# A change to a kernel

A Trainium2 kernel in raw Bass. Each change is traced through the code before it is run; then its result is given, and at the end why.

## The inputs

From the reference program:

~~~python
D_MODEL = 1024
BATCH = 1
SEQ = 256
DEPTH = 1
N_HEADS_ATTN = 8
HEAD_DIM = 64
ROPE_DIM = HEAD_DIM // 4
ROPE_THETA = 500000.0
N_HEADS_IDX = 8
IDX_DIM = 64
TOPK_MAX = 256
Q_BLOCK = 128
N_POOL_GROUPS = 4
POOL_GROUP_DIM = 64
POOL_WINDOWS = (2, 4, 8, 16)
N_MEM = 256
N_HEADS_MEM = 4
N_BRANCHES = 3
N_EXPERTS = 32
TOP_K = 4
D_EXPERT = D_MODEL
SWIGLU_ALPHA = 1.702
SWIGLU_LIMIT = 7.0
MOE_BLOCK = 128
EPS = 1e-6
ATTN_W = N_HEADS_ATTN * HEAD_DIM
POOL_W = N_POOL_GROUPS * POOL_GROUP_DIM
MEM_W = N_HEADS_MEM * HEAD_DIM
IDXQ_W = N_HEADS_IDX * IDX_DIM
IN_SPLITS = (ATTN_W, ATTN_W, ATTN_W, IDXQ_W, IDX_DIM, N_HEADS_IDX, POOL_W, MEM_W)
IN_W = sum(IN_SPLITS)
kernel_name = "hybrid_dsa_pool_memory_moe_block"
_drawn_inputs = setup_inputs
def setup_inputs(seed: int = 0) -> dict:
    key = jax.random.key(seed)
    ks = jax.random.split(key, 24)
    f32 = jnp.float32
    L = DEPTH
    def nrm(k, shape, fan_in):
        return jax.random.normal(k, shape, f32) * (fan_in ** -0.5)
    def gain(k, shape):
        return 1.0 + 0.05 * jax.random.normal(k, shape, f32)
    def bias(k, shape, s=0.02):
        return s * jax.random.normal(k, shape, f32)
    return {
        "x": jax.random.normal(ks[0], (BATCH, SEQ, D_MODEL), f32),
        "mem": jax.random.normal(ks[1], (BATCH, N_MEM, D_MODEL), f32),
        "norm_mix_g": gain(ks[2], (L, D_MODEL)),
        "w_in": nrm(ks[3], (L, D_MODEL, IN_W), D_MODEL),
        "w_gate": nrm(ks[4], (L, D_MODEL, N_BRANCHES * D_MODEL), D_MODEL),
        "b_gate": bias(ks[5], (L, N_BRANCHES * D_MODEL)),
        "w_proj_attn": nrm(ks[6], (L, ATTN_W, D_MODEL), ATTN_W),
        "w_proj_pool": nrm(ks[7], (L, POOL_W, D_MODEL), POOL_W),
        "w_proj_mem": nrm(ks[8], (L, MEM_W, D_MODEL), MEM_W),
        "pool_w_group": nrm(ks[9], (L, N_POOL_GROUPS, POOL_GROUP_DIM, POOL_GROUP_DIM), POOL_GROUP_DIM),
        "pool_scale": gain(ks[10], (L, POOL_W)),
        "mem_norm_g": gain(ks[11], (L, D_MODEL)),
        "w_mem_kv": nrm(ks[12], (L, D_MODEL, 2 * MEM_W), D_MODEL),
        "w_out": nrm(ks[13], (L, D_MODEL, D_MODEL), D_MODEL),
        "norm_ffn_g": gain(ks[14], (L, D_MODEL)),
        "w_router": nrm(ks[15], (L, D_MODEL, N_EXPERTS), D_MODEL),
        "b_router": bias(ks[16], (L, N_EXPERTS), 0.01),
        "w_up": nrm(ks[17], (L, N_EXPERTS, D_MODEL, 2 * D_EXPERT), D_MODEL),
        "b_up": bias(ks[18], (L, N_EXPERTS, 2 * D_EXPERT)),
        "w_down": nrm(ks[19], (L, N_EXPERTS, D_EXPERT, D_MODEL), D_EXPERT),
        "b_down": bias(ks[20], (L, N_EXPERTS, D_MODEL)),
        "norm_final_g": gain(ks[21], (D_MODEL,)),
    }
def setup_inputs(seed=0):
    import zlib
    import numpy as np
    out = dict(_drawn_inputs(seed))
    spreads = {}
    factors = {'b_gate': 3.714, 'mem_norm_g': 3.436, 'b_up': 5.587, 'b_down': 6.378}
    for name, (base, spread) in spreads.items():
        noise = np.random.default_rng([zlib.crc32(name.encode()), seed]).standard_normal(out[name].shape)
        drawn = base * np.exp(spread * noise) if base else spread * noise
        out[name] = __import__('jax').numpy.asarray(drawn.astype(out[name].dtype))
    for name, factor in factors.items():
        out[name] = (out[name] * factor).astype(out[name].dtype)
    return out
~~~

## The kernel

This version passes the check below. Parts that the changes do not touch are left out, as marked.

~~~python
from contextlib import ExitStack
import concourse.bass as bass
from concourse import mybir
F32 = mybir.dt.float32
BF16 = mybir.dt.bfloat16
F32R = mybir.dt.float32r
I32 = mybir.dt.int32
ALU = mybir.AluOpType
ACT = mybir.ActivationFunctionType
AX = mybir.AxisListType
P = 128
S = 256
B = S // P
D = 1024
KC = D // P
M = 256
HEADS = 8
IHEADS = 8
# ... lines 19 to 21 left out
HD = 64
# ... lines 23 to 25 left out
G = 4
# ... lines 27 to 37 left out
C_Q, C_K, C_V, C_IQ, C_IK, C_IW, C_U, C_QM = 0, 512, 1024, 1536, 2048, 2112, 2120, 2376
IN_W = 2632
A_W = C_QM - C_IK
GB = 2 * KC + 2
N_CONST = 9
RING_SLOTS = 4
# ... lines 44 to 50 left out
RING_W = DOWN0 + DOWN_SLOTS * DOWN_W
# ... lines 52 to 63 left out
UNITS = [(name, "rows", j) for name in ("A", "IQ", "Q", "K", "V") for j in range(KC // 2)]
# ... lines 65 to 68 left out
P_UNIT = UNITS.index(("P", "cols", 0))
O_UNIT = UNITS.index(("O0", "rows", 0))
# ... lines 71 to 73 left out
UNIT_SLOTS = 3
UNIT_W = 1024
def psum_jobs():
    jobs = [("gains", "dve")]
# ... lines 78 to 101 stand in the diff
    jobs += [(("x2T", 0, 0), "act"), (("x2T", 1, 0), "act")]
    jobs += [(("out", 0, 1), "dve"), (("out", 1, 1), "dve")]
    jobs += [(("x2T", 0, 1), "act"), (("x2T", 1, 1), "act"), ("logits", "dve")]
    jobs += [("pos", "dve"), ("total", "dve")]
    return jobs
# ... lines 107 to 110 left out
EMPTIED = {}
for _o in ("act", "dve"):
    for _n, _name in enumerate([j for j, o in JOBS if o == _o]):
        EMPTIED[_name] = _n + 1
# ... lines 115 to 122 left out
def unit_read(u):
    name, kind, j = UNITS[u]
    if name in ("O0", "O1"):
        hf = int(name[1])
# ... lines 127 to 136 left out
def hybrid_layer_kernel(nc, x, mem, w_in, w_gate, w_proj_attn, w_proj_pool, w_proj_mem, gains, pool_w_group,
# ... lines 138 to 140 left out
    with ctx:
        def sb(name, shape, dt=F32):
            return ctx.enter_context(nc.sbuf_tensor(name, shape, dt))
        def sem(name):
            return ctx.enter_context(nc.semaphore(name))
        ring_at = nc.sbuf_base + (-nc.sbuf_base) % 32
        ring = sb("ring", [P, RING_W])
# ... lines 148 to 151 left out
        h_s = sb("h_s", [P, B, D])
        xn_at = nc.sbuf_base + (-nc.sbuf_base) % 32
        xn_area = sb("xn_area", [P, B, D])
# ... lines 155 to 161 left out
        mem_s = at("mem_s", [P, B, D], mem_at)
# ... lines 163 to 173 left out
        memT = at("memT", [P, KC, M], memT_at)
# ... lines 175 to 182 left out
        pT_s = sb("pT_s", [P, 2, 2 * S])
        wg_s = sb("wg_s", [P, G // 2, HD])
        br_s = sb("br_s", [P, B, NE])
        ident = sb("ident", [P, P])
        iota = sb("iota", [P, P])
        before = sb("before", [P, P])
        ones = sb("ones", [P, P])
        causal = sb("causal", [P, P])
        rope = sb("rope", [P, B, 2 * ROPE])
# ... lines 192 to 197 stand in the diff
        eps_s = sb("eps_s", [P, 1])
        warm = sb("warm", [P, 1])
        top8 = sb("top8", [P, 2, 8])
        sm = sb("sm", [P, 2, 8])
        rt = sb("rt", [P, B, 36])
        rt_m = sb("rt_m", [P, B, 36])
        rt8 = sb("rt8", [P, B, 8])
        sel = sb("sel", [P, B, NE])
        gex = sb("gex", [P, B, NE])
# ... lines 207 to 210 left out
        def view(area, start, *dims):
            n = 1
            for d in dims:
                n *= d
            flat = area[:].rearrange("p a b -> p (a b)") if len(area.shape) == 3 else area[:]
            flat = flat[:, start:start + n]
            if len(dims) == 2:
                return flat.rearrange("p (a b) -> p a b", a=dims[0])
            if len(dims) == 3:
                return flat.rearrange("p (a b c) -> p a b c", a=dims[0], b=dims[1])
            return flat
        iq_s = view(gate_area, 0, B, 512)
        q_s = view(gate_area, 1024, B, 512)
        k_s = view(gate_area, 2048, B, 512)
        iqT = view(gate_area, 3072, 4, S)
        pool_a = view(gate_area, 4096, B, G, S)
        gates = gate_area
        qmT = view(xn_area, 0, 2, S)
        kmT = view(xn_area, 512, 2, M)
# ... lines 230 to 233 left out
        v_s = view(vp_area, 0, B, HEADS * HD)
# ... lines 235 to 239 left out
        bias = view(ib_area, P + 2 * S, P + S)
# ... lines 241 to 248 left out
        out_lo = [at(f"out_lo{i}", [P, UNIT_W], where, F32R)
                  for i, where in enumerate((gm_at + 4 * UNIT_W, gm_at + 12 * UNIT_W, xT_at + 4 * (KC * S + UNIT_W)))]
        u_s = view(misc, 0, B, G * HD)
        ik_s = view(misc, 512, B, 2 * HD)
# ... lines 253 to 258 stand in the diff
        b_rows = view(mem_s, 0, 512 + 256)
        b_split = [view(mem_s, 768 + 384 * i, 384).bitcast(BF16) for i in range(3)]
        b_part = misc[:, :].bitcast(BF16)
        wr_s = rope_t[:, :, :, :].rearrange("p a h r -> p (a h r)").rearrange("p (k e) -> p k e", e=NE)
# ... lines 263 to 280 left out
        psum = ctx.enter_context(nc.psum_tensor("psum", [P, 8, 512], F32))
        got_x = [sem(f"got_x{b}") for b in range(B)]
        got_mem = sem("got_mem")
        got_gains = sem("got_gains")
        got_ident = sem("got_ident")
# ... lines 286 to 291 left out
        got_block = [sem(f"got_block{i}") for i in range(RING_SLOTS)]
        got_piece = [sem(f"got_piece{i}") for i in range(WSLOTS)]
        bank_filled = sem("bank_filled")
        act_emptied = sem("act_emptied")
        dve_emptied = sem("dve_emptied")
        merged_hi_ready = sem("merged_hi_ready")
# ... lines 298 to 303 stand in the diff
        xT_hi_ready = sem("xT_hi_ready")
        got_eps = sem("got_eps")
        inverse = sem("inverse")
        lin_ready = sem("lin_ready")
        squares = sem("squares")
        scaled = sem("scaled")
# ... lines 310 to 352 left out
        def unit_views(u):
            name, kind, j = UNITS[u]
            cols = {"A": A_W, "QM": 256, "P": D}.get(name, 512)
            w = ring_block(FRONT.index("PA" if name == "P" else name), cols)
            src = w[:, 2 * j:2 * j + 2, :] if kind == "rows" else w[:, :, j * P:(j + 1) * P]
# ... lines 358 to 363 left out
        def block_arrived(eng, name):
            n = FRONT.index(name)
            eng.wait_ge(got_block[n % RING_SLOTS], 16 * (n // RING_SLOTS + 1))
            return n
        def both_arrived(eng):
            block_arrived(eng, "PA")
            n = FRONT.index("PPM")
            eng.wait_ge(got_block[n % RING_SLOTS], 16 * (n // RING_SLOTS + 2))
        def bank(name):
            return psum[:, BANK[name], :]
        def rounds_of(eng):
# ... lines 375 to 385 stand in the diff
                   "O0": [(rows(w_out[0])[:, :, 0:512], 0)], "O1": [(rows(w_out[0])[:, :, 512:1024], 0)]}
            for g in range(6):
                src[f"G{g}"] = [(wgt[:, :, 512 * g:512 * (g + 1)], 0)]
            for n, name in enumerate(FRONT):
                if n >= RING_SLOTS:
                    before_it = FRONT[n - RING_SLOTS]
                    if before_it in LAST_SPLIT:
                        sp.wait_ge(lo_ready, LAST_SPLIT[before_it])
                    else:
                        sp.wait_ge(bank_filled, LAST_USE[before_it])
                for ap, at in src[name]:
                    k, cols = ap.shape[1], ap.shape[2]
                    s = (n % RING_SLOTS) * RS + at
                    dst = ring[:, s:s + k * cols].rearrange("p (k n) -> p k n", n=cols)
                    sp.dma_start(dst, ap).then_inc(got_block[n % RING_SLOTS], 16)
                if name == "A":
                    sp.dma_start(rope[:], rope_c.rearrange("(b p) c -> p b c", p=P)).then_inc(got_rope, 16)
                    sp.dma_start(mem_s[:], mem.rearrange("a (b p) d -> p (a b) d", p=P)).then_inc(got_mem, 16)
                if name == "K":
# ... lines 405 to 409 left out
                    for dst, s in consts:
                        sp.dma_start(dst, s).then_inc(got_const, 16)
            def load(e, n, slot):
# ... lines 413 to 416 left out
                sp.dma_start(wslot[slot], src_w).then_inc(got_piece[slot], 16)
# ... lines 418 to 422 left out
            sp.wait_ge(bias_split, 1)
            for i in range(3):
                for q in range(4):
                    rows_of, row = slice(NE * q, NE * (q + 1)), slice(NE * i, NE * (i + 1))
                    sp.dma_start(b_part[row, 512 * q:512 * q + 512], b_split[i][rows_of, 0:512]).then_inc(got_parts, 16)
                    sp.dma_start(b_part[row, UP_W + 256 * q:UP_W + 256 * q + 256], b_split[i][rows_of, 512:768])\
                      .then_inc(got_parts, 16)
            sp.wait_ge(bank_filled, FILLED["o", PAIRS - 1])
            load(1, 0, 6)
            sp.wait_ge(lo_ready, LAST_SPLIT["P"])
            load_over("PA")
            load_over("PPM")
            sp.wait_ge(got_parts, 24 * 16)
            sp.wait_ge(merged_lo_ready, KC)
            load(1, 1, 7)
            sp.wait_ge(lo_ready, LAST_SPLIT["O0"])
            load_over("O0")
            sp.wait_ge(unit_used, unit_read(O_UNIT + EARLY_O - 1)[1])
            for q in range(4, 6):
# ... lines 442 to 448 stand in the diff
            def load_group(g, first):
                e0, n_group = g
                for m in range(first, GROUP * PIECES):
                    sp.wait_ge(piece_used, n_group * (GROUP * PIECES) + PIECE_BEFORE[m] + 1)
                    load(e0 + m // PIECES, m % PIECES, SLOT_OF[m])
            load_group((0, 0), WSLOTS)
            with sp.Fori(1, NE // GROUP) as g:
                load_group((g * GROUP, g), 0)
            sp.wait_ge(route_done, 1)
# ... lines 458 to 462 left out
            for n in range(2 * B):
                b, cols = n // 2, slice(n % 2 * 512, n % 2 * 512 + 512)
                sp.wait_ge(g_final, n + 1)
                sp.dma_start(out[0, b * P:(b + 1) * P, cols], fin[:, b, cols]).then_inc(stored, 16)
            sp.wait_ge(stored, 16 * 2 * B)
        @block.gpsimd
        def _(pool):
            nc.gpsimd.memset(ones[:], 1.0).then_inc(ones_set, 1)
            for u in range(len(UNITS)):
                src, hi, lo = unit_views(u)
                pool.wait_ge(hi_ready, u + 1)
                nc.gpsimd.tensor_tensor(lo, src, hi.bitcast(F32), ALU.subtract).then_inc(lo_ready, 1)
        @block.scalar
        def _(act):
            own = [0]
            def link(ins):
                own[0] += 1
                ins.then_inc(act_own, 1)
                act.wait_ge(act_own, own[0])
            act.dma_start(ident[:], ident_c).then_inc(got_ident, 16)
            act.dma_start(graw[0:gains.shape[0], :], gains).then_inc(got_gains, 16)
            def squares_of(src, at, b, unused=None):
                return nc.scalar.activation(view(gate_area, 2048 + 1024 * b, D) if unused is None else unused, src[:, b, :],
                                            ACT.Square, accum_out=st[:, at + b:at + b + 1])
            def root(at):
                nc.scalar.activation(st[:, at + 4:at + 6], st[:, at:at + 2], ACT.Sqrt, bias=eps_s[:, 0:1],
                                     scale=1.0 / D).then_inc(squares, 1)
            def split(u):
# ... lines 491 to 513 stand in the diff
                for c in range(2):
# ... lines 515 to 571 stand in the diff
            for j in range(2):
                copy(("qT", j), qT[:, 2 * j:2 * j + 2, :], pair)
            for j in range(2):
# ... lines 575 to 586 stand in the diff
                    act.wait_ge(bank_filled, FILLED["pT", n - 2])
                for b in range(B):
                    if n < MHEADS:
                        src_ap, w = bank(("sc", n))[:, b * M:(b + 1) * M], M
                    else:
                        src_ap, w = lg_s[:, n % 2, b * P:P + b * S], P * (b + 1)
                    ins = nc.scalar.activation(p_s[:, n % 2, b * S:b * S + w], src_ap, ACT.Exp,
                                               bias=sm[:, n % 2, b:b + 1], scale=HD ** -0.5,
                                               accum_out=sm[:, n % 2, 2 + b:3 + b])
                    if n < MHEADS and b == B - 1:
                        ins.then_inc(act_emptied, 1)
                        act.wait_ge(act_emptied, EMPTIED["sc", n])
                        nc.scalar.copy(sm[:, n % 2, 6:7], sm[:, n % 2, 2:3]).then_inc(exp_ready, 1)
                    elif b == B - 1:
                        ins.then_inc(exp_ready, 1)
            def copy_pT(n):
# ... lines 603 to 605 left out
                if n < MHEADS:
                    nc.scalar.activation(pT_s[:, n % 2, :], t, ACT.Copy).then_inc(act_emptied, 1)
                else:
                    nc.scalar.activation(pT_s[:, n % 2, 0:S + P], t[:, 0:S + P], ACT.Copy).then_inc(act_emptied, 1)
            act.wait_ge(dve_emptied, EMPTIED["mix"])
# ... lines 611 to 635 left out
            def copy_x2T(b, hf):
                t = empty(("x2T", b, hf))
                nc.scalar.activation(x2T[:, 4 * hf:4 * hf + 4, b * P:(b + 1) * P],
                                     t.rearrange("p (k s) -> p k s", k=4), ACT.Copy).then_inc(act_emptied, 1)
# ... lines 640 to 642 left out
            act.wait_ge(dve_emptied, EMPTIED["out", 0, 1])
            link(squares_of(h_s, 16, 0, gf_bc))
            copy_x2T(0, 1)
            act.wait_ge(dve_emptied, EMPTIED["out", 1, 1])
# ... lines 647 to 655 left out
            def copy_gathered(i):
                act.wait_ge(gathered, i + 1)
                nc.scalar.activation(xe_s, psum[:, XE_BANK, :], ACT.Copy).then_inc(xe_copied, 1)
# ... lines 659 to 666 left out
            with act.Fori(0, rounds) as r:
                with act.Fori(0, NE // GROUP) as g:
                    for u in range(GROUP):
# ... lines 670 to 672 left out
                        nc.scalar.activation(sig, glu, ACT.Sigmoid, scale=ALPHA).then_inc(sig_ready, 1)
                        copy_gathered(i + 1)
                        act.wait_ge(put_turned, i + 1)
                        nc.scalar.activation(putT, psum[:, PUT_BANK, 0:B * P].rearrange("p (b c) -> p b c", b=B),
                                             ACT.Copy).then_inc(putT_ready, 1)
# ... lines 678 to 682 left out
                        nc.scalar.activation(y_s, psum[:, DOWN_BANK, :], ACT.Copy).then_inc(y_ready, 1)
            nc.scalar.activation(warm[:], eps_s[:], ACT.Sqrt)
            for b in range(B):
                act.wait_ge(added, 4 * NE * rounds + 2 * (b + 1))
                squares_of(h_s, 24, b).then_inc(last_squares, 1)
                act.wait_ge(last_squares, b + 1)
                nc.scalar.activation(st[:, 28 + b:29 + b], st[:, 24 + b:25 + b], ACT.Sqrt, bias=eps_s[:, 0:1],
                                     scale=1.0 / D).then_inc(squares, 1)
        @block.vector
        def _(dve):
            own = [0]
            def link(ins):
                own[0] += 1
                ins.then_inc(dve_own, 1)
                dve.wait_ge(dve_own, own[0])
            nc.vector.memset(eps_s[:], EPS).then_inc(got_eps, 1)
            def inverse_rms(at, count):
                dve.wait_ge(squares, count)
                nc.vector.reciprocal(st[:, at + 6:at + 8], st[:, at + 4:at + 6]).then_inc(inverse, 1)
                dve.wait_ge(inverse, count)
            def scale_rows(dst, src, at, count):
                inverse_rms(at, count)
                for b in range(B):
                    nc.vector.tensor_scalar(dst[:, b, :], src[:, b, :], st[:, at + 6 + b:at + 7 + b], None, ALU.mult)\
                      .then_inc(scaled, 1)
            def empty(name):
                dve.wait_ge(bank_filled, FILLED[name])
# ... lines 710 to 716 stand in the diff
                for c in range(2):
                    k = 2 * j + c
                    ins = nc.vector.scalar_tensor_tensor(out=xT_lo[:, k, :], in0=t[:, c * S:(c + 1) * S],
# ... lines 720 to 736 stand in the diff
                cc = rope[:, b:b + 1, 0:ROPE].to_broadcast([P, heads, ROPE])
                s1 = rope[:, b:b + 1, ROPE:ROPE + HALF].to_broadcast([P, heads, HALF])
                s2 = rope[:, b:b + 1, ROPE + HALF:2 * ROPE].to_broadcast([P, heads, HALF])
                c, s = rope_t[:, 0, 0:heads, :], rope_t[:, 1, 0:heads, :]
                nc.vector.tensor_tensor(c, v[:, :, 0:ROPE], cc, ALU.mult)
                nc.vector.tensor_tensor(s[:, :, 0:HALF], v[:, :, HALF:ROPE], s1, ALU.mult)
                link(nc.vector.tensor_tensor(s[:, :, HALF:ROPE], v[:, :, 0:HALF], s2, ALU.mult))
                nc.vector.tensor_tensor(v[:, :, 0:ROPE], c, s, ALU.add).then_inc(roped, 1)
                rotated[0] += 1
                dve.wait_ge(roped, rotated[0])
            dve.wait_ge(got_rope, 16)
            for b in range(B):
                rotate(ik_s, b, 2)
            for b in range(B):
                dve.wait_ge(act_emptied, EMPTIED["IQ", b])
                rotate(iq_s, b, HEADS)
            for j in range(4):
                t = empty(("memT", j))
                for c in range(2):
                    k = 2 * j + c
# ... lines 757 to 768 stand in the diff
                    cols = slice(b * P, P + b * S)
                    if h == 0:
                        ins = nc.vector.tensor_scalar(idx[:, cols], relu_s[:, h % 2, cols], iw_s[:, b, h:h + 1], None,
                                                      ALU.mult)
                    else:
                        ins = nc.vector.scalar_tensor_tensor(out=idx[:, cols], in0=relu_s[:, h % 2, cols],
                                                             scalar=iw_s[:, b, h:h + 1], in1=idx[:, cols],
                                                             op0=ALU.mult, op1=ALU.add)
                ins.then_inc(relu_used, 1)
                dve.wait_ge(relu_used, h + 1)
# ... lines 779 to 784 stand in the diff
                    link(nc.vector.max(out=top8[:, b, :], in_=idx[:, cols]))
                    link(nc.vector.match_replace(out=idx[:, cols], in_to_replace=top8[:, b, :], in_values=idx[:, cols],
                                                 imm_value=TAKEN))
                if first + n == TOPK // 8:
                    link(nc.vector.tensor_scalar(bias[:, cols], idx[:, cols], (TAKEN - BIG) / 2, UNSEL, ALU.is_gt,
                                                 ALU.mult))
                    d = slice(2 * b * P, (2 * b + 1) * P)
                    link(nc.vector.tensor_tensor(bias[:, d], bias[:, d], causal[:], ALU.add))
            t = empty("pool")
            nc.vector.tensor_copy(pooledT, t.rearrange("p (g s) -> p g s", g=2)).then_inc(dve_emptied, 1)
# ... lines 795 to 800 left out
            ins.then_inc(dve_emptied, 1)
# ... lines 802 to 809 left out
            def maxima(n):
# ... lines 811 to 815 left out
                else:
# ... lines 817 to 821 left out
                    ins.then_inc(dve_emptied, 1)
                    dve.wait_ge(dve_emptied, EMPTIED["sc", n])
# ... lines 824 to 829 left out
            def normalise(n):
                dve.wait_ge(exp_ready, n + 1)
                link(nc.vector.reciprocal(sm[:, n % 2, 4:6], sm[:, n % 2, 2:4]))
                for b in range(B):
                    w = M if n < MHEADS else P * (b + 1)
                    ins = nc.vector.tensor_scalar(p_s[:, n % 2, b * S:b * S + w], p_s[:, n % 2, b * S:b * S + w],
                                                  sm[:, n % 2, 4 + b:5 + b], None, ALU.mult)
                ins.then_inc(p_ready, 1)
            def take_o(m):
                t = empty(("o", m))
                name, c = ("mem", m) if m < MPAIRS else ("attn", m - MPAIRS)
# ... lines 841 to 863 stand in the diff
                                        ALU.subtract).then_inc(merged_lo_ready, 1)
            for f in range(KC):
                t = []
                for i in range(3):
                    t.append(empty(("br", f, i))[:, 0:S])
                    ins = nc.vector.scalar_tensor_tensor(out=mix_t[:, 0, :] if i == 1 else t[i],
                                                         in0=gates[:, KC * i + f, :], scalar=1.0, in1=t[i], op0=ALU.add,
                                                         op1=ALU.mult)
# ... lines 872 to 880 left out
            for hf in range(2):
                for b in range(B):
                    t = empty(("out", b, hf))
                    cols = slice(hf * 512, hf * 512 + 512)
                    nc.vector.scalar_tensor_tensor(out=h_s[:, b, cols], in0=t, scalar=0.5, in1=h_s[:, b, cols],
                                                   op0=ALU.mult, op1=ALU.add).then_inc(dve_emptied, 1)
                    dve.wait_ge(dve_emptied, EMPTIED["out", b, hf])
                    nc.vector.tensor_tensor(xn2[:, b, cols], h_s[:, b, cols], g2_bc[:, cols], ALU.mult)\
                      .then_inc(scaled, 1)
# ... lines 890 to 896 left out
            ins.then_inc(dve_emptied, 1)
            dve.wait_ge(dve_emptied, EMPTIED["logits"])
# ... lines 899 to 927 left out
            nc.vector.scalar_tensor_tensor(out=posm[:, :, 0:NE], in0=pos, scalar=1.0, in1=sel[:], op0=ALU.add,
                                           op1=ALU.mult).then_inc(dve_emptied, 1)
            dve.wait_ge(dve_emptied, EMPTIED["pos"])
# ... lines 931 to 934 left out
            nc.vector.reduce_max(rsm[:, 6:7], t[:, 0:NE], AX.X).then_inc(dve_emptied, 1)
            dve.wait_ge(dve_emptied, EMPTIED["total"])
# ... lines 937 to 941 left out
            def take_back(n):
                for j in range(4):
                    b, hf = j // 2, j % 2
# ... lines 945 to 953 left out
            with dve.Fori(0, rounds) as r:
                with dve.Fori(0, NE // GROUP) as g:
                    for u in range(GROUP):
# ... lines 957 to 966 left out
                        nc.vector.tensor_scalar(glu, psum[:, 0, :], LIMIT, None, ALU.min).then_inc(glu_ready, 1)
                        dve.wait_ge(up_done, i + 1)
                        nc.vector.tensor_scalar(lin, psum[:, 1, :], LIMIT, -LIMIT, ALU.min, ALU.max).then_inc(lin_ready, 1)
# ... lines 970 to 974 left out
                        nc.vector.tensor_tensor(act_s, lin, sig, ALU.mult).then_inc(act_ready, 1)
# ... lines 976 to 978 left out
            for b in range(B):
                dve.wait_ge(squares, 4 + b)
                nc.vector.reciprocal(st[:, 30 + b:31 + b], st[:, 28 + b:29 + b]).then_inc(inverse, 1)
                dve.wait_ge(inverse, 4 + b)
                dve.wait_ge(added, 4 * NE * rounds + 2 * (b + 1))
                dve.wait_ge(got_late, 32)
                for hf in range(2):
                    cols = slice(hf * 512, hf * 512 + 512)
                    nc.vector.scalar_tensor_tensor(out=fin[:, b, cols], in0=h_s[:, b, cols],
                                                   scalar=st[:, 30 + b:31 + b], in1=gf_bc[:, cols], op0=ALU.mult,
                                                   op1=ALU.mult).then_inc(g_final, 1)
        @block.tensor
        def _(pe):
            def fill(name):
                n = FILLED[name] - 1
                if n >= 8:
                    prev, who = JOBS[n - 8]
                    pe.wait_ge(emptied[who], EMPTIED[prev])
                return bank(name)
            def done(ins):
                ins.then_inc(bank_filled, 1)
            def keep_busy(t, count):
                for _ in range(count):
                    nc.tensor.matmul(t[:, 3 * P:4 * P], ones[:], ones[:], start=True, stop=True)
            pe.wait_ge(ones_set, 1)
            keep_busy(psum[:, 7, :], 11)
            pe.wait_ge(got_ident, 16)
            pe.wait_ge(got_gains, 16)
# ... lines 1007 to 1025 stand in the diff
                n_unit[0] += 1
                pe.wait_ge(lo_ready, u + 1)
                return unit_views(u)[1:]
            def three_passes(t, lhs, rhs, first, last):
                for n, (a, b) in enumerate(((0, 0), (0, 1), (1, 0))):
                    ins = nc.tensor.matmul(t, lhs[a], rhs[b], start=(first and n == 0), stop=(last and n == 2))
                return ins
            def project(name, cols):
                t = [fill((name, b)) for b in range(B)]
                for j in range(KC // 2):
                    if name == "A":
                        pe.wait_ge(dve_emptied, EMPTIED["xT", j])
                    hi, lo = next_unit()
                    for i in range(2):
                        k = 2 * j + i
                        for b in range(B):
                            s = slice(b * P, (b + 1) * P)
                            ins = three_passes(t[b][:, 0:cols], (xT_hi[:, k, s], xT_lo[:, k, s]),
                                               (hi[:, i, :], lo[:, i, :]), k == 0, k == KC - 1)
                            if k == KC - 1:
                                done(ins)
                    if j < KC // 2 - 1:
# ... lines 1048 to 1054 stand in the diff
                t = fill(("iqT", j))
                for c in range(2):
                    for b in range(B):
                        ins = nc.tensor.transpose(t[:, c * S + b * P:c * S + (b + 1) * P],
                                                  iq_s[:, b, (2 * j + c) * P:(2 * j + c + 1) * P], ident[:])
                done(ins)
            t = fill("ikT")
            for b in range(B):
                ins = nc.tensor.transpose(t[:, b * P:(b + 1) * P], ik_s[:, b, :], ident[:])
            done(ins)
            project("K", 512)
            pe.wait_ge(act_emptied, EMPTIED["ikT"])
# ... lines 1067 to 1086 left out
            pe.wait_ge(dve_emptied, EMPTIED["pool"])
# ... lines 1088 to 1108 left out
            pe.wait_ge(dve_emptied, EMPTIED["memT", 3])
# ... lines 1110 to 1148 left out
            def attend(m):
                t = fill(("o", m))
                pe.wait_ge(act_emptied, EMPTIED["pT", 2 * m + 1])
                for s in range(2):
                    for i in range(2):
                        part = slice(HD * i, HD * (i + 1))
                        n = 2 * m + i
                        if m < MPAIRS:
                            v, cols = vm_s[:, s, n * HD:(n + 1) * HD], slice(0, S)
                        else:
                            v, cols = v_s[:, s, (n - MHEADS) * HD:(n - MHEADS + 1) * HD], slice(s * P, S)
                        ins = nc.tensor.matmul(t[part, cols], v, pT_s[:, i, s * S:s * S + cols.stop - cols.start],
                                               start=(s == 0), stop=(s == 1))
                done(ins)
# ... lines 1163 to 1168 stand in the diff
                gate(4 * m + 1)
                turn_p(2 * m)
                turn_p(2 * m + 1)
                if m + 1 == MPAIRS:
                    pe.wait_ge(act_emptied, EMPTIED["kT", 1])
                if m + 1 < PAIRS:
                    scores(m + 1)
                gate(4 * m + 2)
# ... lines 1177 to 1181 left out
            pe.wait_ge(dve_emptied, EMPTIED["o", PAIRS - 1])
# ... lines 1183 to 1194 left out
            def out_unit(t, hf, j):
                hi, lo = next_unit()
                for b in range(B):
                    for i in range(2):
                        k = 2 * j + i
                        if hf == 0 and b == 0:
# ... lines 1201 to 1203 left out
                                           k == 0, k == KC - 1)
                    if j == KC // 2 - 1:
                        done(ins)
                if j < KC // 2 - 1:
# ... lines 1208 to 1214 stand in the diff
                done(ins)
            def logits(b, hf):
                pe.wait_ge(act_emptied, EMPTIED["x2T", b, hf])
                for k in range(4 * hf, 4 * hf + 4):
# ... lines 1219 to 1221 left out
            t = [fill(("out", b, 0)) for b in range(B)]
# ... lines 1223 to 1262 left out
            def put_back(n):
                pe.wait_ge(y_ready, n + 1)
                pe.wait_ge(putT_ready, n + 1)
                for j in range(4):
                    b, hf = j // 2, j % 2
# ... lines 1268 to 1270 left out
            def bank_free(n):
                last = [name for name, _ in JOBS if BANK[name] == n][-1]
                pe.wait_ge(emptied[OWNER[last]], EMPTIED[last])
# ... lines 1274 to 1278 left out
            pe.wait_ge(dve_emptied, EMPTIED["total"])
            pe.wait_ge(act_emptied, EMPTIED["x2T", 1, 1])
# ... lines 1281 to 1354 left out
    before = np.triu(np.ones((P, P), f), 1)
# ... lines 1356 to 1396 left out
~~~

## The check

Each version is built for the chip and then run in the instruction-level simulator with its race detector on. The run must end, and the outputs must be finite and agree with the reference within bounds. A version can fail by a data race, a semaphore race, a deadlock, NaN or inf, wrong values, a read of memory that it has not written, or a refusal by the build. The simulator fills memory that was never written with NaN and refuses most reads of bytes that still belong to an earlier tile.

## Change 1, to the kernel above

~~~diff
--- before.py
+++ after.py
@@ -78,24 +78,24 @@
     jobs += [(("xT", j), "dve") for j in range(4)]
     jobs += [(("A", b), "dve") for b in range(B)]
     jobs += [(("IQ", b), "act") for b in range(B)]
-    jobs += [(("memT", j), "dve") for j in range(4)]
+    jobs += [(("memT", j), "dve") for j in range(4)] + [("rstd", "dve")]
     jobs += [(("Q", b), "act") for b in range(B)]
     jobs += [(("iqT", j), "act") for j in range(2)] + [("ikT", "act")]
     jobs += [(("K", b), "act") for b in range(B)]
     jobs += [(("idx", h), "act") for h in range(IHEADS)]
     jobs += [("pool", "dve")]
     jobs += [(("V", b), "act") for b in range(B)] + [("mix", "dve")]
-    jobs += [("qmT", "act"), ("kmT", "act"), ("vm", "act")]
+    jobs += [("qmT", "dve"), ("kmT", "act"), ("vm", "act")]
     jobs += [(("qT", j), "act") for j in range(2)] + [(("kT", j), "act") for j in range(2)]
     jobs += [(("sc", n), "act") for n in range(2)]
     for m in range(PAIRS):
-        jobs += [(("gate", 4 * m + i), "act") for i in range(2)]
+        jobs += [(("gate", 4 * m + i), "dve") for i in range(2)]
         jobs += [(("pT", 2 * m + i), "act") for i in range(2)]
         if m + 1 < PAIRS:
             jobs += [(("sc", 2 * m + 2 + i), "act" if m + 1 < MPAIRS else "dve") for i in range(2)]
-            jobs += [(("gate", 4 * m + 2 + i), "act") for i in range(2)] + [(("o", m), "dve")]
+            jobs += [(("gate", 4 * m + 2 + i), "dve") for i in range(2)] + [(("o", m), "dve")]
         else:
-            jobs += [(("gate", 4 * m + 2), "act"), (("o", m), "dve"), (("gate", 4 * m + 3), "act")]
+            jobs += [(("gate", 4 * m + 2), "dve"), (("o", m), "dve"), (("gate", 4 * m + 3), "dve")]
     for f in range(KC):
         jobs += [(("br", f, i), "mix") for i in range(3)]
     jobs += [(("out", 0, 0), "dve"), (("out", 1, 0), "dve")]
@@ -192,6 +192,7 @@
         rope_t = sb("rope_t", [P, 2, 8, ROPE])
         gT = sb("gT", [P, 64])
         gate_b = sb("gate_b", [P, 3 * KC])
+        rstd_bc = sb("rstd_bc", [P, S])
         expert_f = sb("expert_f", [96, NE])
         expert_b = sb("expert_b", [96, NE], BF16)
         st = sb("st", [P, 32])
@@ -253,6 +254,7 @@
         iw_s = view(misc, 768, B, IHEADS)
         graw = view(misc, 1024, P)[0:64]
         pooledT = view(pT_s, 0, G // 2, S)
+        diagonal = view(pT_s, 0, B, P)
         relu_s = lg_s
         mix_t = view(memT, 0, 2, S)
         x2T = memT
@@ -298,6 +300,9 @@
         merged_lo_ready = sem("merged_lo_ready")
         emptied = {"act": act_emptied, "dve": dve_emptied, "mix": merged_lo_ready}
         ones_set = sem("ones_set")
+        got_first = [sem(f"got_first{i}") for i in range(3)]
+        diagonal_set = sem("diagonal_set")
+        gates_ready = sem("gates_ready")
         hi_ready = sem("hi_ready")
         lo_ready = sem("lo_ready")
         unit_used = sem("unit_used")
@@ -375,11 +380,16 @@
             return nc.values_load(rounds_i[0:1, 0:1], engines=[eng.engine], min_val=1, max_val=MAX_ROUNDS)
         @block.sync
         def _(sp):
-            for b in range(B):
-                sp.dma_start(h_s[:, b, :], x[0, b * P:(b + 1) * P, :]).then_inc(got_x[b], 16)
             win = rows(w_in[0])
+            first_block = ring[:, 0:KC * A_W].rearrange("p (k n) -> p k n", n=A_W)
+            sp.dma_start(h_s[:, 0, :], x[0, 0:P, :]).then_inc(got_x[0], 16)
+            sp.dma_start(first_block[:, 0:2, :], win[:, 0:2, C_IK:C_QM]).then_inc(got_first[0], 16)
+            sp.dma_start(h_s[:, 1, :], x[0, P:S, :]).then_inc(got_x[1], 16)
+            sp.dma_start(first_block[:, 2:4, :], win[:, 2:4, C_IK:C_QM]).then_inc(got_first[1], 16)
+            sp.dma_start(first_block[:, 4:6, :], win[:, 4:6, C_IK:C_QM]).then_inc(got_first[2], 16)
+            sp.dma_start(first_block[:, 6:8, :], win[:, 6:8, C_IK:C_QM]).then_inc(got_block[0], 16)
             wgt = rows(w_gate[0])
-            src = {"A": [(win[:, :, C_IK:C_QM], 0)], "IQ": [(win[:, :, C_IQ:C_IK], 0)], "Q": [(win[:, :, C_Q:C_K], 0)],
+            src = {"A": [], "IQ": [(win[:, :, C_IQ:C_IK], 0)], "Q": [(win[:, :, C_Q:C_K], 0)],
                    "K": [(win[:, :, C_K:C_V], 0)], "V": [(win[:, :, C_V:C_IQ], 0)], "QM": [(win[:, :, C_QM:IN_W], 0)],
                    "KV": [(rows(w_mem_kv[0]), 0)], "PA": [(rows(w_proj_attn[0]), 0)],
                    "PPM": [(rows(w_proj_pool[0]), 0), (rows(w_proj_mem[0]), 2048)],
@@ -442,7 +452,7 @@
                 load(0, q, q)
             sp.wait_ge(lo_ready, LAST_SPLIT["O1"])
             load_over("O1")
-            sp.wait_ge(scaled, 4 * B)
+            sp.wait_ge(scaled, 3 * B)
             load(1, 2, 8)
             sp.wait_ge(bank_filled, FILLED["logits"])
             load(1, 3, 9)
@@ -491,23 +501,21 @@
                 if u in UNIT_BEFORE:
                     which, value = unit_read(UNIT_BEFORE[u])
                     act.wait_ge({"unit_used": unit_used, "bank_filled": bank_filled}[which], value)
-                if u == 0 or UNITS[u][0] != UNITS[u - 1][0]:
+                if u < 3:
+                    act.wait_ge(got_first[u], 16)
+                elif u == 3:
+                    block_arrived(act, "A")
+                elif UNITS[u][0] != UNITS[u - 1][0]:
                     if UNITS[u][0] == "P":
                         both_arrived(act)
                     else:
                         block_arrived(act, UNITS[u][0])
                 src, hi, _ = unit_views(u)
                 nc.scalar.activation(hi, src, ACT.Copy).then_inc(hi_ready, 1)
-            act.wait_ge(got_eps, 1)
-            nc.scalar.activation(warm[:], eps_s[:], ACT.Sqrt)
-            for b in range(B):
-                act.wait_ge(got_x[b], 16)
-                ins = squares_of(h_s, 0, b)
-            link(ins)
-            root(0)
             def empty(name):
                 act.wait_ge(bank_filled, FILLED[name])
                 return bank(name)
+            split(0)
             act.wait_ge(dve_emptied, EMPTIED["gains"])
             for j in range(4):
                 t = empty(("xT", j))
@@ -515,57 +523,68 @@
                     k = 2 * j + c
                     ins = nc.scalar.activation(xT_hi[:, k, :], t[:, c * S:(c + 1) * S], ACT.Copy, scale=gT[:, k:k + 1])
                 ins.then_inc(xT_hi_ready, 1)
-                if j == 1:
-                    split(0)
-            for u in range(1, 4):
-                split(u)
+                if j < 2:
+                    split(j + 1)
+            split(3)
             split(4)
+            act.wait_ge(got_eps, 1)
+            nc.scalar.activation(warm[:], eps_s[:], ACT.Sqrt)
+            squares_of(h_s, 0, 0)
+            split(5)
+            link(squares_of(h_s, 0, 1))
+            root(0)
+            split(6)
             act.wait_ge(got_mem, 16)
             squares_of(mem_s, 8, 0)
+            split(7)
             link(squares_of(mem_s, 8, 1))
             root(8)
-            for u in range(5, 11):
+            for u in range(8, 11):
                 split(u)
             def copy(name, dst, part=None):
                 t = empty(name)
                 src_ap = t if part is None else part(t)
                 nc.scalar.activation(dst, src_ap, ACT.Copy).then_inc(act_emptied, 1)
+            def copy_scaled(name, b, dst):
+                nc.scalar.activation(dst, empty((name, b)), ACT.Copy, scale=st[:, 6 + b:7 + b]).then_inc(act_emptied, 1)
             def pair(t):
                 return t.rearrange("p (c s) -> p c s", c=2)
-            for b in range(B):
-                copy(("IQ", b), iq_s[:, b, :])
+            act.wait_ge(inverse, 1)
+            for b in range(B):
+                copy_scaled("IQ", b, iq_s[:, b, :])
             for u in range(11, 15):
                 split(u)
             for b in range(B):
-                copy(("Q", b), q_s[:, b, :])
+                copy_scaled("Q", b, q_s[:, b, :])
             for j in range(2):
                 copy(("iqT", j), iqT[:, 2 * j:2 * j + 2, :], pair)
             copy("ikT", ikT, lambda t: t[:, 0:S])
             for u in range(15, 19):
                 split(u)
             for b in range(B):
-                copy(("K", b), k_s[:, b, :])
+                copy_scaled("K", b, k_s[:, b, :])
             for h in range(IHEADS):
                 if h >= 2:
                     act.wait_ge(relu_used, h - 1)
                 t = empty(("idx", h))
                 nc.scalar.activation(relu_s[:, h % 2, :], t[:, 0:P + S], ACT.Relu, scale=HD ** -0.5)\
                   .then_inc(act_emptied, 1)
+                if h == 5:
+                    split(19)
             nc.scalar.activation(warm[:], eps_s[:], ACT.Exp)
             act.wait_ge(bank_filled, FILLED["memT", 3])
             for q in range(4):
                 rows_of = slice(NE * q, NE * (q + 1))
                 act.dma_start(b_rows[rows_of, 0:512], b_up[0][:, 512 * q:512 * q + 512]).then_inc(got_bias, 16)
                 act.dma_start(b_rows[rows_of, 512:768], b_down[0][:, 256 * q:256 * q + 256]).then_inc(got_bias, 16)
-            for u in range(19, 23):
+            for u in range(20, 23):
                 split(u)
             for b in range(B):
-                copy(("V", b), v_s[:, b, :])
+                copy_scaled("V", b, v_s[:, b, :])
             split(23)
             split(24)
             act.wait_ge(roped, 8)
             act.dma_start(wr_s, rows(w_router[0])).then_inc(got_router, 16)
-            copy("qmT", qmT, pair)
             act.wait_ge(bank_filled, FILLED["vm"])
             copy("kmT", kmT, pair)
             copy("vm", vm_s, pair)
@@ -575,12 +594,12 @@
                 copy(("kT", j), kT[:, 2 * j:2 * j + 2, :], pair)
             link(nc.scalar.mul(gate_b[:], gT[:, GB:GB + 3 * KC], 0.5))
             def gate(m):
-                t = empty(("gate", m))
-                nc.scalar.activation(gates[:, m, :], t[:, 0:S], ACT.Tanh, bias=gate_b[:, m:m + 1], scale=0.5)\
-                  .then_inc(act_emptied, 1)
                 u = 22 + m + UNIT_SLOTS
                 if u < len(UNITS):
                     split(u)
+                act.wait_ge(dve_emptied, EMPTIED["gate", m])
+                nc.scalar.activation(gates[:, m, :], gates[:, m, :], ACT.Tanh, bias=gate_b[:, m:m + 1], scale=0.5)\
+                  .then_inc(gates_ready, 1)
             def exps(n):
                 act.wait_ge(max_ready, n + 1)
                 if n >= 2:
@@ -710,7 +729,6 @@
                 return bank(name)
             t = empty("gains")
             nc.vector.tensor_copy(gT[:, 0:gains.shape[0]], t[:, 0:gains.shape[0]]).then_inc(dve_emptied, 1)
-            scale_rows(xn_area, h_s, 0, 1)
             for j in range(4):
                 t = empty(("xT", j))
                 dve.wait_ge(xT_hi_ready, j + 1)
@@ -720,17 +738,23 @@
                                                          scalar=gT[:, k:k + 1], in1=xT_hi[:, k, :].bitcast(F32),
                                                          op0=ALU.mult, op1=ALU.subtract)
                 ins.then_inc(dve_emptied, 1)
-            scale_rows(mem_s, mem_s, 8, 2)
+            inverse_rms(0, 1)
             for b in range(B):
                 t = empty(("A", b))
+                rstd = st[:, 6 + b:7 + b]
                 o = C_U - C_IK
-                nc.vector.tensor_copy(u_s[:, b, :], t[:, o:o + G * HD])
-                nc.vector.tensor_copy(ik_s[:, b, 0:HD], t[:, 0:HD])
-                nc.vector.tensor_copy(ik_s[:, b, HD:2 * HD], t[:, 0:HD])
+                nc.vector.tensor_scalar(u_s[:, b, :], t[:, o:o + G * HD], rstd, None, ALU.mult)
+                nc.vector.tensor_scalar(ik_s[:, b, 0:HD], t[:, 0:HD], rstd, None, ALU.mult)
+                nc.vector.tensor_scalar(ik_s[:, b, HD:2 * HD], t[:, 0:HD], rstd, None, ALU.mult)
                 o = C_IW - C_IK
-                nc.vector.tensor_scalar(iw_s[:, b, :], t[:, o:o + IHEADS], IHEADS ** -0.5, None, ALU.mult)\
+                nc.vector.tensor_scalar(iw_s[:, b, :], t[:, o:o + IHEADS], rstd, IHEADS ** -0.5, ALU.mult, ALU.mult)\
                   .then_inc(dve_emptied, 1)
                 dve.wait_ge(dve_emptied, EMPTIED["A", b])
+            scale_rows(mem_s, mem_s, 8, 2)
+            dve.wait_ge(got_ident, 16)
+            for b in range(B):
+                nc.vector.tensor_scalar(diagonal[:, b, :], ident[:], st[:, 6 + b:7 + b], None, ALU.mult)\
+                  .then_inc(diagonal_set, 1)
             rotated = [0]
             def rotate(t, b, heads):
                 v = t[:, b, :].rearrange("p (h d) -> p h d", h=heads)
@@ -757,12 +781,12 @@
                     ins = nc.vector.tensor_scalar(memT[:, k, :], t[:, c * M:(c + 1) * M], gT[:, KC + k:KC + k + 1],
                                                   None, ALU.mult)
                 ins.then_inc(dve_emptied, 1)
+            t = empty("rstd")
+            nc.vector.tensor_copy(rstd_bc[:], t[:, 0:S]).then_inc(dve_emptied, 1)
+            dve.wait_ge(dve_emptied, EMPTIED["rstd"])
             for b in range(B):
                 dve.wait_ge(act_emptied, EMPTIED["Q", b])
                 rotate(q_s, b, HEADS)
-            for b in range(B):
-                dve.wait_ge(act_emptied, EMPTIED["K", b])
-                rotate(k_s, b, HEADS)
             for h in range(IHEADS):
                 dve.wait_ge(act_emptied, EMPTIED["idx", h])
                 for b in range(B):
@@ -779,6 +803,9 @@
             dve.wait_ge(got_const, 16 * N_CONST)
             nc.vector.tensor_tensor(idx[:, 0:P], idx[:, 0:P], causal[:], ALU.add)
             link(nc.vector.tensor_tensor(idx[:, 2 * P:3 * P], idx[:, 2 * P:3 * P], causal[:], ALU.add))
+            for b in range(B):
+                dve.wait_ge(act_emptied, EMPTIED["K", b])
+                rotate(k_s, b, HEADS)
             def take_top(b, first, n):
                 cols = slice(b * P, P + b * S)
                 for _ in range(first, first + n):
@@ -841,23 +868,38 @@
                 hi, lo = (y[:, c, :] for y in y_parts[name])
                 link(nc.vector.tensor_copy(hi, t[:, 0:S]))
                 nc.vector.tensor_tensor(lo, t[:, 0:S], hi.bitcast(F32), ALU.subtract).then_inc(dve_emptied, 1)
+            def scale_gate(m):
+                t = empty(("gate", m))
+                nc.vector.tensor_tensor(gates[:, m, :], t[:, 0:S], rstd_bc[:], ALU.mult).then_inc(dve_emptied, 1)
+            t = empty("qmT")
+            for c in range(2):
+                ins = nc.vector.tensor_tensor(qmT[:, c, :], t[:, c * S:(c + 1) * S], rstd_bc[:], ALU.mult)
+            ins.then_inc(dve_emptied, 1)
             bias_parts()
             for n in range(2):
                 maxima(n)
             for n in range(2):
                 normalise(n)
             for m in range(PAIRS):
+                scale_gate(4 * m)
+                scale_gate(4 * m + 1)
                 if m + 1 < PAIRS:
                     for n in (2 * m + 2, 2 * m + 3):
                         maxima(n)
+                    scale_gate(4 * m + 2)
                     for n in (2 * m + 2, 2 * m + 3):
                         normalise(n)
-                take_o(m)
+                    scale_gate(4 * m + 3)
+                    take_o(m)
+                else:
+                    scale_gate(4 * m + 2)
+                    take_o(m)
+                    scale_gate(4 * m + 3)
                 if m == 3:
                     hi, lo = y_parts["pool"]
                     link(nc.vector.tensor_copy(hi, y_pool))
                     link(nc.vector.tensor_tensor(lo, y_pool, hi.bitcast(F32), ALU.subtract))
-            dve.wait_ge(act_emptied, EMPTIED["gate", 3 * KC - 1])
+            dve.wait_ge(gates_ready, 3 * KC)
             def take_merged_lo(f):
                 dve.wait_ge(merged_hi_ready, f + 1)
                 nc.vector.tensor_tensor(merged_lo[f], bank(("br", f, 0))[:, 0:S], merged_hi[:, f, :].bitcast(F32),
@@ -1007,19 +1049,18 @@
             t = fill("gains")
             n = gains.shape[0]
             done(nc.tensor.transpose(t[:, 0:n], graw[0:n, :], ident[0:n, 0:n]))
-            def transposes(kind, src, count_sem, count):
+            def transposes(kind, src, arrived):
                 for j in range(4):
                     t = fill((kind, j))
                     for c in range(2):
                         k = 2 * j + c
                         for b in range(B):
-                            if j == 0 and c == 0 and count_sem is not None:
-                                pe.wait_ge(count_sem, count + b)
+                            if j == 0 and c == 0:
+                                pe.wait_ge(*arrived[b])
                             ins = nc.tensor.transpose(t[:, c * S + b * P:c * S + (b + 1) * P],
                                                       src[:, b, k * P:(k + 1) * P], ident[:])
                     done(ins)
-            keep_busy(psum[:, 7, :], 9)
-            transposes("xT", xn_area, scaled, 1)
+            transposes("xT", h_s, [(got_x[b], 16) for b in range(B)])
             n_unit = [0]
             def next_unit():
                 u = n_unit[0]
@@ -1048,7 +1089,12 @@
                         ins.then_inc(unit_used, 1)
             project("A", A_W)
             project("IQ", 512)
-            transposes("memT", mem_s, scaled, 3)
+            transposes("memT", mem_s, [(scaled, b + 1) for b in range(B)])
+            t = fill("rstd")
+            pe.wait_ge(diagonal_set, B)
+            for b in range(B):
+                ins = nc.tensor.matmul(t[:, b * P:(b + 1) * P], ones[:], diagonal[:, b, :], start=True, stop=True)
+            done(ins)
             project("Q", 512)
             pe.wait_ge(roped, 4)
             for j in range(2):
@@ -1163,6 +1209,7 @@
             def gate(m):
                 chunk_T(fill(("gate", m))[:, 0:S], True)
             pe.wait_ge(act_emptied, EMPTIED["vm"])
+            pe.wait_ge(dve_emptied, EMPTIED["qmT"])
             scores(0)
             for m in range(PAIRS):
                 gate(4 * m)
@@ -1208,7 +1255,7 @@
                     ins.then_inc(unit_used, 1)
             def turn_h(b, hf):
                 t = fill(("x2T", b, hf))
-                pe.wait_ge(scaled, 2 * B + 2 * hf + b + 1)
+                pe.wait_ge(scaled, B + 2 * hf + b + 1)
                 for c in range(4):
                     k = 4 * hf + c
                     ins = nc.tensor.transpose(t[:, c * P:(c + 1) * P], xn2[:, b, k * P:(k + 1) * P], ident[:])
~~~

### Trace

1. Hunks in order.
 - JOBS: "rstd" added after memT; qmT and all gates move from act to dve.
 - New `rstd_bc` [P,256]; `diagonal` laid over `pT_s` columns 0..255; semaphores `got_first[0..2]`, `diagonal_set`, `gates_ready`.
 - sync: x loads interleave with block A in four pieces; `src["A"]` becomes empty; one `scaled` wait goes from 4B to 3B.
 - ACT: splits 0..10 reordered, squares of `h_s` moved later, IQ/Q/K/V copies scaled, `split(19)` inside the idx loop, qmT copy dropped, gates tanh in place.
 - DVE: no `xn_area` scaling; A outputs scaled, diagonal, rstd copy, K rotation later, qmT and gate scaling.
 - PE: xT transposes read `h_s`; rstd matmul; qmT wait; `turn_h` count.

2. Block A. Do pieces and waits match? Unit j reads `w[:, 2 * j:2 * j + 2, :]`. Units 0, 1, 2 wait `got_first[u]` at 16 for rows 0:2, 2:4, 4:6; u == 3 calls `block_arrived(act, "A")`, which for slot 0 is 16, given only by rows 6:8. The empty `src["A"]` prevents another increment, and the next user of slot 0 brings it to 32. Each piece has its own semaphore, so no wait can be met by another piece. GPSIMD reads the source after `hi_ready`, hence after ACT's wait. Closed.

3. Who orders ACT's read of `h_s`, now that its `got_x` waits are gone? PE waits `pe.wait_ge(*arrived[b])`, (got_x[b],16) for both b, before filling xT. ACT passes `empty(("xT", j))` before `squares_of(h_s, 0, 0)`. That bank_filled edge carries both loads. The first squares call has no link of its own, but ACT is strict FIFO by the Trainium skill's PSUM page, and the link sits on the second, later accumulator; `root` follows it. `got_eps` is waited before `warm` and `root`.

4. Early splits: a cycle? With three unit slots, split(3) needs unit 0 used, i.e. PE's A with j=0, which waits EMPTIED xT 0. ACT has already produced all four xT_hi, so DVE can finish all xT. split(5) needs unit 2, split(6) unit 3 (A filled), split(7) unit 4 (IQ j=0). IQ banks are jobs 7 and 8; job 8 waits only gains. `root(0)` comes after split(5), which needs no A emptying. DVE's `inverse_rms(0, 1)` then opens. split(10) needs unit 7, IQ's end, without any IQ copy. No cycle.

5. Job numbers: gains 0, xT 1-4, A 5-6, IQ 7-8, memT 9-12, rstd 13, Q 14-15, iqT 16-17, ikT 18, K 19-20, idx 21-28, pool 29, V 30-31, mix 32, qmT 33, kmT 34, vm 35, qT 36-37, kT 38-39, sc 40-41, gate0 42. rstd waits A0; Q1 waits IQ0, copied before split(11); idx0 waits rstd. All are earlier work.

6. rstd: is its operand written? DVE waits inverse 1 and got_ident, writes both diagonals, each incrementing `diagonal_set`; PE waits 2. `ones` was waited through ones_set. ones.T times a diagonal gives rstd[n] on every partition. Both matmuls use start in one bank over disjoint columns; the second clears bits but not data, as the Trainium skill's PSUM page says, and nothing accumulates. DVE copies and waits EMPTIED rstd. `pooledT` overwrites the diagonal only after the pool bank is filled, later in PE order. Closed.

7. Counts. `scaled`: mem gives 2, xn2 gives 4, total 6 = 3B. memT waits 1 and 2; turn_h starts at B+1 = 3 and ends at 6. Correct. squares and inverse keep 1 for h and 2 for mem. `roped`: ik 2, iq 4, q 6, k 8; PE's 4 still means ik and iq, ACT's 8 still means all rotations, before `wr_s` overwrites `rope_t`.

8. Values. Q, K, V, IQ use `scale=st[:, 6 + b:7 + b]`, after `act.wait_ge(inverse, 1)`; token is the partition there. u, ik and iw are scaled likewise. qmT and gates have tokens on columns, so `rstd_bc` is right. kmT and vm come from normalised mem. The gate bias is added after scaling. Rotation is linear. The two-tensor multiplies have one PSUM input and one SBUF input, which is legal.

9. `split(19)` at h == 5: can ACT block with idx 6, 7 uncopied? Unit 19 is V j=3 and its slot belongs to unit 16, V j=0. PE must finish idx, pool and V j=0. Fills: idx6 (27) waits K0, idx7 waits K1, pool waits idx0, V0 waits idx1, V1 waits idx2; all copied by then. lo_ready 17 was supplied by split(16). The danger is `pe.wait_ge(dve_emptied, EMPTIED["pool"])`, since DVE empties pool only after all idx. If V followed that wait, a cycle would exist. The call for V is in left-out lines; JOBS places V between pool and mix, and the wait suits mix. The printed lines show no cycle.

10. K rotation after the idx sums: does anything before idx need it? ACT's idx copies need only relu_used and banks. The wait for roped 8 comes after the V copies, and DVE can reach 8 once idx 7 is copied. Closed on printed lines.

11. DVE emptying order for m = 0: qmT, gate0, gate1, (sc2, sc3 belong to act), gate2, gate3, o0. For m = 2: gate8, gate9, sc6, sc7, gate10, gate11, o2. Last, m = 5: gate20, gate21, gate22, o5, gate23. Each agrees with JOBS, so the cumulative counts mean the right bank.

12. ACT against DVE in that loop: DVE does `scale_gate(4 * m + 3)` after normalise(2m+3), which needs exps(2m+3). If ACT called gate(4m+3) before that exps, both would stick. Its loop is left out, but for m = 0 the old JOBS put act-owned sc 2, 3 before gates 2, 3, which makes the exps come first. PE reaches gate 4m+2 after scores(m+1) without normalise(2m+2). Banks: sc5 is job 56 and waits gate2 (48), long scaled; o0 (50) waits gate0. In ACT's gate, the split now precedes the wait: split(25+m) needs unit 22+m, read by PE, not scaled by DVE. No cycle shown.

13. Overwrites: gates 0..23 cover iq_s, q_s, k_s, iqT and pool_a. DVE writes gate m after PE fills it, behind PE's transposes and idx matmuls in order. Tanh waits `EMPTIED["gate", m]`; DVE's merge waits `gates_ready` 24 = 3·KC. qmT is awaited by PE before scores(0). `rstd_bc` adds 1 KiB per partition; the total cannot be formed.

14. Weighing. No fault is established. The riskiest access is ACT's `h_s` read without its own DMA wait, closed by `empty(("xT", j))`; the riskiest order is split(19), resting on V preceding the pool wait. A deadlock there is the leading alternative. The forecast is a pass.

Verdict before the run: it passes the check (chance of passing: 80 in 100).

### Result

The version passed the check. It also gave the right result on a Trainium2 chip.

## Why change 1 passed

A near version failed with a semaphore race:

~~~text
SemaphoreRace: Activation (I-1223) waits for semaphore $131 got_first >= 16, which can be met by SP (I-76) (incremented it to 16) and also by SP (I-79) (incremented it to 48): on hardware the wait may pass after either.
~~~

From that version to this one:

~~~diff
--- before.py
+++ after.py
@@ -301,5 +301,5 @@
         emptied = {"act": act_emptied, "dve": dve_emptied, "mix": merged_lo_ready}
         ones_set = sem("ones_set")
-        got_first = sem("got_first")
+        got_first = [sem(f"got_first{i}") for i in range(3)]
         diagonal_set = sem("diagonal_set")
         gates_ready = sem("gates_ready")
@@ -384,8 +384,8 @@
             first_block = ring[:, 0:KC * A_W].rearrange("p (k n) -> p k n", n=A_W)
             sp.dma_start(h_s[:, 0, :], x[0, 0:P, :]).then_inc(got_x[0], 16)
-            sp.dma_start(first_block[:, 0:2, :], win[:, 0:2, C_IK:C_QM]).then_inc(got_first, 16)
+            sp.dma_start(first_block[:, 0:2, :], win[:, 0:2, C_IK:C_QM]).then_inc(got_first[0], 16)
             sp.dma_start(h_s[:, 1, :], x[0, P:S, :]).then_inc(got_x[1], 16)
-            sp.dma_start(first_block[:, 2:4, :], win[:, 2:4, C_IK:C_QM]).then_inc(got_first, 16)
-            sp.dma_start(first_block[:, 4:6, :], win[:, 4:6, C_IK:C_QM]).then_inc(got_first, 16)
+            sp.dma_start(first_block[:, 2:4, :], win[:, 2:4, C_IK:C_QM]).then_inc(got_first[1], 16)
+            sp.dma_start(first_block[:, 4:6, :], win[:, 4:6, C_IK:C_QM]).then_inc(got_first[2], 16)
             sp.dma_start(first_block[:, 6:8, :], win[:, 6:8, C_IK:C_QM]).then_inc(got_block[0], 16)
             wgt = rows(w_gate[0])
@@ -503,5 +503,5 @@
                     act.wait_ge({"unit_used": unit_used, "bank_filled": bank_filled}[which], value)
                 if u < 3:
-                    act.wait_ge(got_first, 16 * (u + 1))
+                    act.wait_ge(got_first[u], 16)
                 elif u == 3:
                     block_arrived(act, "A")
~~~

The place where it could most easily have broken is block A's arrival in four pieces, since three of them need arrival signals of their own. Each now has one: the loads of rows 0:2, 2:4 and 4:6 carry `got_first[0]`, `got_first[1]` and `got_first[2]`, the fourth carries `got_block[0]`, and ACT waits `act.wait_ge(got_first[u], 16)`. With one increment of 16 per semaphore, 16 can only mean that piece has landed.

The near version put three loads on one `got_first` and waited `16 * (u + 1)`. The message shows the wait for 16, which is u = 0, meetable by SP (I-76), to 16, and also by SP (I-79), to 48. These are likely the first and third piece; the message does not name the rows.

The rule comes from the message (a wait that different increments can meet) and from the Trainium skill's DMA page: one semaphore per in-flight slot, because a later DMA's early engine completions can fill an earlier one's count. `split(0)` could then convert rows that had not all landed. The near version on a chip: not run. Keeping `src["A"]` empty leaves `got_block[0]` with one first increment. The passing version gave the right result on a chip.

The trace in hindsight. The forecast was right. Step 2 decided it: "Each piece has its own semaphore, so no wait can be met by another piece", which is exactly what the near version lacked. Recounted: rstd is job 13, gate0 job 42, sc5 job 56; `scaled` ends at 6, `roped` at 8, and `gates_ready` at 24.

Step 2's next user of slot 0 rests on `FRONT`, whose order is left out. Step 9 rests on the unseen place of V's projection before the pool wait, step 12 on ACT's unseen loop. The pass settles those two deadlock doubts and the space doubt of step 13. Step 14 named ACT's `h_s` read as the riskiest access; the semaphore per piece was the nearer risk.

To carry over. When one load is cut into several DMAs that are in flight together and each piece is awaited separately, check that every piece has its own semaphore rather than rising thresholds on a shared one.
